# A change to a kernel

A Trainium2 kernel in Tile for eight cores. Each change is traced through the code before it is run; then its result is given, and at the end why.

## The inputs

From the reference program:

~~~python
D_MODEL = 1024
BATCH = 1
SEQ = 512
DEPTH = 2
CHUNK = 64
MEM_LEN = 256
Q_BLOCK = 128
RMS_EPS = 1e-6
NEG_INF = -1e30
FOX_HEAD_DIM = 64
FOX_HEADS = (D_MODEL // 2) // FOX_HEAD_DIM
DIFF_QK_DIM = 64
DIFF_V_DIM = 2 * DIFF_QK_DIM
DIFF_HEADS = (D_MODEL // 2) // DIFF_V_DIM
ATTN_IN_WIDTH = 3 * FOX_HEADS * FOX_HEAD_DIM + FOX_HEADS + DIFF_HEADS * (4 * DIFF_QK_DIM + DIFF_V_DIM)
MLSTM_HEADS = 4
MLSTM_V_DIM = D_MODEL // MLSTM_HEADS
MLSTM_QK_DIM = MLSTM_V_DIM // 2
MLSTM_CONV = 4
MLSTM_IN_WIDTH = 2 * MLSTM_HEADS * MLSTM_QK_DIM + 2 * MLSTM_HEADS * MLSTM_V_DIM + 2 * MLSTM_HEADS
XATTN_HEADS = 4
XATTN_HEAD_DIM = D_MODEL // XATTN_HEADS
D_FF = 256 * math.ceil(8 * D_MODEL / 3 / 256)
FFN_CONV = 3
N_EVEN = (DEPTH + 1) // 2
N_ODD = DEPTH // 2
kernel_name = "fox_diff_mlstm_convffn_hybrid"
~~~

The reference program's inputs, by name, type and shape, before any split over the cores:

~~~text
x: bfloat16 [1, 512, 1024]
mem: bfloat16 [1, 256, 1024]
mix_norm: bfloat16 [2, 1024]
xattn_norm: bfloat16 [2, 1024]
mem_norm: bfloat16 [2, 1024]
ffn_norm: bfloat16 [2, 1024]
attn_w_in: bfloat16 [1, 1024, 3080]
attn_fox_bf: bfloat16 [1, 8]
diff_lq1: bfloat16 [1, 64]
diff_lk1: bfloat16 [1, 64]
diff_lq2: bfloat16 [1, 64]
diff_lk2: bfloat16 [1, 64]
diff_subln: bfloat16 [1, 128]
attn_w_out: bfloat16 [1, 1024, 1024]
mlstm_w_in: bfloat16 [1, 1024, 3080]
mlstm_conv_qk: bfloat16 [1, 4, 1024]
mlstm_b_i: bfloat16 [1, 4]
mlstm_b_f: bfloat16 [1, 4]
mlstm_head_norm: bfloat16 [1, 1024]
mlstm_w_out: bfloat16 [1, 1024, 1024]
xattn_wq: bfloat16 [2, 1024, 1024]
xattn_wkv: bfloat16 [2, 1024, 2048]
xattn_wo: bfloat16 [2, 1024, 1024]
ffn_w_up: bfloat16 [2, 1024, 5632]
ffn_conv_w: bfloat16 [2, 3, 5632]
ffn_conv_b: bfloat16 [2, 5632]
ffn_w_down: bfloat16 [2, 2816, 1024]
final_norm: bfloat16 [1024]
~~~

## The kernel

This version passes the check below. Parts that the changes do not touch are left out, as marked.

~~~python
import math
import numpy as np
import concourse.bass as bass
from concourse import mybir
BF = mybir.dt.bfloat16
F32 = mybir.dt.float32
HF = mybir.dt.float16
A = mybir.AluOpType
ACT = mybir.ActivationFunctionType
AX = mybir.AxisListType
G8 = [list(range(8))]
EPS = 1e-6
S = 512
KT = 8
NEG = -1e30
LAM0 = 0.8 - 0.6 * math.exp(0.0)
def input_shard_spec():
    return {"ffn_w_down": (None, ("core_a", "core_b", "hbm"), None)}
def kernel(tc, ins, outs):
    nc = tc.nc
    V, SC, PE, GP, SP = nc.vector, nc.scalar, nc.tensor, nc.gpsimd, nc.sync
    from contextlib import ExitStack
    es = ExitStack()
    with es:
# ... lines 25 to 28 left out
        tp = es.enter_context(tc.sbuf_pool(name="tmp", bufs=2))
# ... lines 30 to 34 left out
        EPE, EACT, EDVE = mybir.EngineType.PE, mybir.EngineType.Activation, mybir.EngineType.DVE
        def ps(shape, dt=F32):
            return pp.tile(shape, dt, name="ps", tag="ps")
        def warm(n):
            w = ps([128, S])
            for _ in range(n):
                PE.matmul(w[:], ones[:, 0:128], ones[:], start=True, stop=True)
        trib = cp.tile([128, 512], BF, name="trib")
        ones = cp.tile([128, 512], BF, name="ones")
        V.memset(ones[:], 1.0)
        ident_f = cp.tile([128, 128], F32, name="ident_f")
        GP.memset(ident_f[:], 0.0)
        GP.affine_select(out=ident_f[:], in_=ident_f[:], compare_op=A.not_equal, fill=1.0, base=0,
                         pattern=[[-1, 128]], channel_multiplier=1)
        ident = cp.tile([128, 128], BF, name="ident")
        V.tensor_copy(ident[:], ident_f[:])
        ident_h = cp.tile([128, 128], HF, name="ident_h")
        V.tensor_copy(ident_h[:], ident_f[:])
        tri = cp.tile([128, 512], F32, name="tri")
        GP.memset(tri[:], -1.0)
        GP.affine_select(out=tri[:], in_=tri[:], compare_op=A.is_ge, fill=0.0, base=0,
                         pattern=[[1, 512]], channel_multiplier=-1)
        V.tensor_copy(trib[:], tri[:])
        epsc = cp.tile([128, 1], F32, name="epsc")
        V.memset(epsc[:], EPS)
        l16c = cp.tile([128, 1], F32, name="l16c")
        V.memset(l16c[:], math.log(1.0 / 16))
        l08c = cp.tile([128, 1], F32, name="l08c")
        V.memset(l08c[:], math.log(1.0 - LAM0))
        le2c = cp.tile([128, 1], F32, name="le2c")
        V.memset(le2c[:], math.log(EPS / 2))
        maskF = cp.tile([128, 128], BF, name="maskF")
        GP.memset(maskF[:], 0.0)
        GP.affine_select(out=maskF[:], in_=maskF[:], compare_op=A.is_ge, fill=NEG, base=0,
                         pattern=[[-1, 128]], channel_multiplier=1)
        maskT = cp.tile([128, 128], F32, name="maskT")
        GP.memset(maskT[:], 0.0)
        GP.affine_select(out=maskT[:], in_=maskT[:], compare_op=A.is_ge, fill=NEG, base=0,
                         pattern=[[1, 128]], channel_multiplier=-1)
        maskD = cp.tile([128, 128], BF, name="maskD")
        V.memset(maskD[:], 0.0)
        V.memset(maskD[0:64, 64:128], NEG)
        vv = ap_.tile([128, 4, 256], F32, name="vv")
        V.memset(vv[:, :, 0:128], 0.0)
        qkF = [ap_.tile([65, S], F32, name=f"qkF{j}") for j in range(2)]
        qkD = [ap_.tile([128, S], F32, name=f"qkD{j}") for j in range(2)]
        V.memset(qkF[0][64:65, :], 1.0)
        gpk = cp.tile([8, 128], BF, name="gpk")
        xb = [ap_.tile([128, 2, 1024], BF, name=f"xb{c}", tag=f"send{c}") for c in range(2)]
# ... lines 84 to 87 left out
        def wslice(name, l, col, n, tile_ap, eng=SP):
            return eng.dma_start(out=tile_ap, in_=ins[name][l, :, bass.ds(col, n)].rearrange("(k p) c -> p k c", p=128))
        win = wp.tile([128, 8, 449], BF, name="win", tag="win")
# ... lines 91 to 95 left out
        wht = wb.tile([128, 2, 8, 449], HF, name="wht", tag="wbA")
        wkh = wb.tile([128, 2, 8, 256], HF, name="wkh", tag="wbB")
        whh, whlo = wht[:, 0], wht[:, 1].bitcast(BF)
        whl = [whh, whlo]
        pack = cp.tile([80, 128], BF, name="pack")
        V.memset(pack[:], 0.0)
        pack2 = cp.tile([16, 128], BF, name="pack2")
        V.memset(pack2[:], 0.0)
        cpk = cp.tile([16, 384], BF, name="cpk")
        V.memset(cpk[:], 0.0)
        mem = ap_.tile([128, 2, 1024], BF, name="mem", tag="hT")
        SP.dma_start(out=mem[:], in_=ins["mem"][0].rearrange("(b p) d -> p b d", p=128))
        wkv = []
        for l in range(2):
            t = wp.tile([128, 8, 256], BF, name=f"wkv{l}")
# ... lines 111 to 113 left out
        foxb = cp.tile([128, 1], BF, name="foxb")
        GP.dma_start(out=foxb[:], in_=ins["attn_fox_bf"][0, bass.ds(pid, 1)].partition_broadcast(128))
        for i, n in enumerate(["mix_norm", "mem_norm", "xattn_norm", "ffn_norm"]):
            GP.dma_start(out=pack[16 * i:16 * i + 16, :], in_=ins[n].rearrange("l (k p) -> (l k) p", p=128))
        GP.dma_start(out=pack[64:72, :], in_=ins["final_norm"].rearrange("(k p) -> k p", p=128))
        GP.dma_start(out=pack[72:73, :], in_=ins["diff_subln"][:, :])
        lamv = cp.tile([128, 4, 64], BF, name="lamv")
        for i, n in enumerate(["diff_lq1", "diff_lk1", "diff_lq2", "diff_lk2"]):
            GP.dma_start(out=lamv[:, i, :], in_=ins[n][0].partition_broadcast(128))
        ifb = cp.tile([128, 2], BF, name="ifb")
        GP.dma_start(out=ifb[:, 0:1], in_=ins["mlstm_b_i"][0, bass.ds(hid, 1)].partition_broadcast(128))
        GP.dma_start(out=ifb[:, 1:2], in_=ins["mlstm_b_f"][0, bass.ds(hid, 1)].partition_broadcast(128))
# ... lines 126 to 130 left out
        GP.dma_start(out=pack2[0:4, :], in_=ins["mlstm_conv_qk"][0, :, bass.ds(hid * 128, 128)])
        GP.dma_start(out=pack2[4:8, :], in_=ins["mlstm_conv_qk"][0, :, bass.ds(512 + hid * 128, 128)])
        GP.dma_start(out=pack2[8:9, :], in_=ins["mlstm_head_norm"][:, bass.ds(pid * 128, 128)])
        def after(dma, inst):
            tc.add_manual_dep(dma.ins, inst.ins.name,
                              mybir.DependencyInfo(mybir.DependencyClass.Sync, mybir.DependencyReason.DATA),
                              reason="keep weight loads clear of the exchanges")
        dmas, mlw = {}, {}
        def big(name, src, tag):
            t = wb.tile([128, 8, 1024], BF, name=name, tag=tag)
            dmas[name] = SP.dma_start(out=t[:], in_=src.rearrange("(k p) c -> p k c", p=128))
            return t
        xwq, xwo, wup, wdn = [None, None], [None, None], [None, None], [None, None]
        def load_up(l):
            wup[l] = wp.tile([128, 8, 704], BF, name=f"wup{l}", tag="wup")
            return [wslice("ffn_w_up", l, pid * 352, 352, wup[l][:, :, 0:352]),
                    wslice("ffn_w_up", l, 2816 + pid * 352, 352, wup[l][:, :, 352:704])]
        def load_down(l):
            wdn[l] = wp.tile([128, 3, 1024], BF, name=f"wdn{l}", tag="wdnn")
            return [SP.dma_start(out=wdn[l][:, 0:2, :], in_=ins["ffn_w_down"][l, 0:256, :].rearrange("(k p) c -> p k c", p=128)),
                    SP.dma_start(out=wdn[l][0:96, 2, :], in_=ins["ffn_w_down"][l, 256:352, :])]
        def rstd_small(ss, n, eng=V):
            r = tp.tile([128, 1], F32, name="rs", tag="rs", bufs=8)
            SC.activation(r[:], ss, ACT.Ln, scale=1.0 / n, bias=epsc[:])
            SC.activation(r[:], r[:], ACT.Exp, scale=-0.5)
            return r
        hl = [(e, k) for e in range(2) for k in range(8)]
        rss = cp.tile([128, 4], F32, name="rss")
        xT = [ap_.tile([128, 4, 512], BF, name=f"xT{c}", tag=f"every{c}") for c in range(2)]
        def weight_split(k, a, b):
            SC.activation(whh[:, k, a:b], win[:, k, a:b], ACT.Copy, scale=g0[:, k:k + 1])
            V.scalar_tensor_tensor(whlo[:, k, a:b], win[:, k, a:b], g0[:, k:k + 1], whh[:, k, a:b], A.mult, A.subtract)
        with tc.manual_schedule(engines={EPE, EACT, EDVE}):
            warm(8)
            for b in range(4):
                junk = tp.tile([128, 1024], BF, name="junk", tag="T2", bufs=7)
                SC.activation(junk[:], xb[b // 2][:, b % 2, :], ACT.Square, accum_out=rss[:, b:b + 1])
                pt = ps([128, 8, 128], BF)
                for k in range(8):
# ... lines 170 to 174 left out
            g0 = cp.tile([128, 8], F32, name="g0")
# ... lines 176 to 178 left out
            warm(4)
            SC.activation(rss[:], rss[:], ACT.Ln, scale=1.0 / 1024, bias=epsc[:])
            SC.activation(rss[:], rss[:], ACT.Exp, scale=-0.5)
            rcb = tp.tile([128, 4, 128], F32, name="rcb", tag="T2", bufs=7)
            V.tensor_copy(rcb[:], rss[:].unsqueeze(2).to_broadcast([128, 4, 128]))
            rb = tp.tile([128, S], F32, name="rb", tag="T2", bufs=7)
# ... lines 185 to 197 left out
            for t, a, b in ((qkD, 64, 128), (qkF, 0, 64)):
                for j in range(2):
                    qk_done = V.scalar_tensor_tensor(t[j][a:b, :], pj[j][a:b, :], 1.0 if j else 0.125, rb[a:b, :], A.mult, A.mult)
        es.enter_context(tc.manual_schedule(engines={EPE}))
        def proj(lhs_fn, m=128, src=None, last=False):
            p = ps([128, S])
            for k in range(8):
                mm = PE.matmul(p[0:m, :], lhs_fn(k), src(k), start=(k == 0), stop=(k == 7))
            return (p, mm) if last else p
# ... lines 207 to 210 left out
        def load_early():
            xwo[0] = big("xwo0", ins["xattn_wo"][0], "wbA")
            load_up(0)
        zc = cp.tile([128, 4], F32, name="zc")
        lz = cp.tile([128, 4], F32, name="lz")
        lzh = cp.tile([128, 4], HF, name="lzh")
        lzl = cp.tile([128, 4], BF, name="lzl")
        foxb_f = cp.tile([128, 1], F32, name="foxb_f")
        with tc.issue_after(qk_done.ins):
            V.tensor_copy(foxb_f[:], foxb[:])
        zlast = [None]
        def values(b):
            p = ps([128, 193])
            for i, (e, k) in enumerate(hl):
                PE.matmul(p[:], xT[k // 4][:, k % 4, b * 128:(b + 1) * 128], whl[e][:, k, 256:449], start=(i == 0), stop=(i == 15))
            zlast[0] = V.tensor_scalar(zc[:, b:b + 1], p[:, 192:193], rss[:, b:b + 1], foxb_f[:], A.mult, A.add)
            SC.activation(vv[:, b, bass.ds(par * 64, 64)], p[:, 0:64], ACT.Copy, scale=rss[:, b:b + 1])
            SC.activation(vv[:, b, 128:256], p[:, 64:192], ACT.Copy, scale=rss[:, b:b + 1])
        def log_forget():
            SC.activation(lz[:], zc[:], ACT.Abs)
            SC.activation(lz[:], lz[:], ACT.Exp, scale=-1.0)
            SC.activation(lz[:], lz[:], ACT.Ln, bias=1.0)
            V.scalar_tensor_tensor(lz[:], zc[:], 0.0, lz[:], A.min, A.subtract)
            V.tensor_copy(lzh[:], lz[:])
            V.tensor_tensor(lzl[:], lz[:], lzh[:], A.subtract)
        def forget_row():
            Fps = ps([65, S])
            for b in range(4):
                for t in (lzh, lzl):
                    PE.matmul(Fps[64:65, b * 128:], t[:, b:b + 1], trib[:, 0:S - b * 128], start=(b == 0 and t is lzh),
                              stop=(b == 3 and t is lzl), skip_group_check=True)
            SC.copy(qkF[1][64:65, :], Fps[64:65, :])
        def exchange(out, inp, **kw):
            with tc.collective(replica_groups=G8, shared_outs=[out[:]], sems=1) as cc:
                (recv,) = cc.sems
                inc = cc.remote_dma_broadcast_einops(out[:], inp[:], remote_sem=recv, **kw)
                cc.wait_inc(recv, inc, acquire=[out[:]])
        def exchange2(outs2, inps, early=False, **kw):
            with tc.collective(replica_groups=G8, shared_outs=[o[:] for o in outs2], sems=2) as cc:
                incs = []
                for o, i, sem in zip(outs2, inps, cc.sems):
                    incs.append(cc.remote_dma_broadcast_einops(o[:], i[:], remote_sem=sem, **kw))
                    if early:
                        cc.wait_inc(sem, incs[-1], acquire=[o[:]])
                if not early:
                    for o, sem, inc in zip(outs2, cc.sems, incs):
                        cc.wait_inc(sem, inc, acquire=[o[:]])
        def attention():
            ops, sps, Ps, PTs, orc = {}, {}, {}, {}, {}
            def logits(i, h):
                n = (i + 1) * 128
                sp_ = ps([128, S])
                a, b = [t[64:128] for t in qkD] if h else [t[:] for t in qkF]
                PE.matmul(sp_[:, 0:n], a[:, i * 128:n], b[:, 0:n], start=True, stop=False)
                PE.matmul(sp_[:, i * 128:n], ident[:], (maskD if h else maskF)[:], start=False, stop=True)
                sps[i, h] = sp_
            def softmax(i, h):
                n = (i + 1) * 128
                sp_ = sps.pop((i, h))
                nm = tp.tile([128, 1], F32, name="nm", tag="nm", bufs=4)
                P = tp.tile([128, S], F32, name="P", tag="T2", bufs=7)
                sm = tp.tile([128, 1], F32, name="sm", tag="sm", bufs=4)
                V.tensor_reduce(nm[:], sp_[:, 0:n], AX.X, A.max, negate=True)
                SC.activation(P[:, 0:n], sp_[:, 0:n], ACT.Exp, bias=nm[:], accum_out=sm[:])
                V.reciprocal(sm[:], sm[:])
                Ps[i, h] = P
                return V.tensor_scalar(P[:, 0:n], P[:, 0:n], sm[:], None, A.mult)
            def transp(i, h):
                n = (i + 1) * 128
                P = Ps.pop((i, h))
                tps = ps([128, S])
                for j in range(i + 1):
                    PE.transpose(tps[:, j * 128:(j + 1) * 128], P[:, j * 128:(j + 1) * 128], ident_f[:])
                PT = tp.tile([128, S], F32, name="PT", tag="T2", bufs=7)
                if i % 2:
                    SC.copy(PT[:, 0:n], tps[:, 0:n])
                else:
                    V.tensor_copy(PT[:, 0:n], tps[:, 0:n])
                PTs[i, h] = PT
            def pv(i, h):
                PT = PTs.pop((i, h))
# ... lines 292 to 296 left out
                if i == 0:
                    oT = ap_.tile([128, S], F32, name=f"oT{h}", tag=f"oT{h}")
                    SC.copy(oT[:, 0:256], ops[h][:, 0:256])
                    V.tensor_copy(oT[:, 256:512], ops[h][:, 256:512])
                    orc[h] = ap_.tile([128, 8, 64], F32, name=f"orc{h}", tag=f"orc{h}")
                    exchange(orc[h], oT, rearrange="R p (S t) -> S p R t")
            def begin(i, h):
                logits(i, h)
                return softmax(i, h)
# ... lines 306 to 342 left out
            with tc.manual_schedule(engines={EDVE, EACT}):
                pv(0, 0)
                dd, dsq = diff_combine(orc[1])
                def mid():
                    orcF = orc[0]
                    V.tensor_tensor(ff[:], orcF[:, 0::2, :], orcF[:, 1::2, :], A.add)
                    V.tensor_copy(fh[:], ff[:])
                    V.tensor_tensor(fl[:], ff[:], fh[:], A.subtract)
                    diff_finish(dd, dsq)
                mem_kv(0, mid)
# ... lines 353 to 355 left out
        memT = ap_.tile([128, 8, 256], BF, name="memT")
        pk = cp.tile([128, 80], F32, name="pk")
        pk2 = cp.tile([128, 16], F32, name="pk2")
# ... lines 359 to 363 left out
        cwf = cp.tile([128, 3, 16], F32, name="cwf")
        def transpose_small():
            pk_ps = ps([128, 80], BF)
            PE.transpose(pk_ps[:], pack[:], ident[0:80, 0:80])
            V.tensor_copy(pk[:], pk_ps[:])
        def transpose_taps():
            pk2_ps = ps([128, 16], BF)
            PE.transpose(pk2_ps[:], pack2[:], ident[0:16, 0:16])
            V.tensor_copy(pk2[:], pk2_ps[:])
            cw_ps = ps([128, 3, 16], BF)
            for m in range(3):
                PE.transpose(cw_ps[:, m, :], cpk[:, m * 128:(m + 1) * 128], ident[0:16, 0:16])
            V.tensor_copy(cwf[:], cw_ps[:])
        mss = cp.tile([128, 2], F32, name="mss")
        mrb = tp.tile([128, 256], F32, name="mrb", tag="T1", bufs=7)
        wkl = ap_.tile([128, 8, 128], BF, name="wkl")
        def mem_prepare():
            for b in range(2):
                junk = tp.tile([128, 1024], BF, name="junk", tag="T2", bufs=7)
                SC.activation(junk[:], mem[:, b, :], ACT.Square, accum_out=mss[:, b:b + 1])
                pt = ps([128, 8, 128], BF)
                for k in range(8):
                    PE.transpose(pt[:, k, :], mem[:, b, k * 128:(k + 1) * 128], ident[:])
                V.tensor_copy(memT[:, :, b * 128:(b + 1) * 128], pt[:])
            SC.activation(mss[:], mss[:], ACT.Ln, scale=1.0 / 1024, bias=epsc[:])
            SC.activation(mss[:], mss[:], ACT.Exp, scale=-0.5)
        def mem_rstd():
            rc2 = tp.tile([128, 2, 128], F32, name="rc2", tag="T1", bufs=7)
            V.tensor_copy(rc2[:], mss[:].unsqueeze(2).to_broadcast([128, 2, 128]))
            mps = ps([128, 256])
            for b in range(2):
                PE.transpose(mps[:, b * 128:(b + 1) * 128], rc2[:, b, :], ident_f[:])
            SC.copy(mrb[:], mps[:])
        def mem_weights(l):
            if 1:
                for k in range(8):
                    g = g_mem(l)[:, k:k + 1]
                    GP.tensor_scalar(wkh[:, l, k, :], wkv[l][:, k, :], g, None, A.mult)
        def mem_remainder(inst):
            with tc.issue_after(inst.ins):
                for k in range(8):
                    V.scalar_tensor_tensor(wkl[:, k, :], wkv[0][:, k, 0:128], g_mem(0)[:, k:k + 1], wkh[:, 0, k, 0:128], A.mult, A.subtract)
        kvs = []
        def mem_kv(l, mid=None):
            if l == 0:
                send = tp.tile([128, 384], F32, name="kvsend", tag="kvsend", bufs=1)
                send_k, send_v = send[:, 0:256], send[:, 256:384].bitcast(HF)
            else:
                send = tp.tile([128, 512], HF, name="kvsend1", tag="kvsend", bufs=1)
                send_k, send_v = send[:, 0:256], send[:, 256:512]
            p = ps([128, 256])
            lhs = [wkh[:, l, k, 0:128] for k in range(8)] + ([wkl[:, k, :] for k in range(8)] if l == 0 else [])
            for i, w in enumerate(lhs):
                PE.matmul(p[:], w, memT[:, i % 8, :], start=(i == 0), stop=(i == len(lhs) - 1))
            V.tensor_tensor(send_k, p[:], mrb[:], A.mult)
            if mid:
                mid()
            p = ps([128, 2, 128])
            for mt in range(2):
                for k in range(8):
                    PE.matmul(p[:, mt, :], memT[:, k, mt * 128:(mt + 1) * 128], wkh[:, l, k, 128:256],
                              start=(k == 0), stop=(k == 7))
                SC.activation(send_v[:, mt * 128:(mt + 1) * 128], p[:, mt, :], ACT.Copy, scale=mss[:, mt:mt + 1])
            kv = ap_.tile([128, 8, 384 if l == 0 else 512], F32 if l == 0 else HF, name=f"kv{l}")
            exchange(kv, send, repeat="R p f -> S p R f")
            if l == 0:
                kvs.append((lambda r, kv=kv: kv[:, r, 0:256],
                            lambda r, a, b, kv=kv: kv[:, r, 256:384].bitcast(HF)[:, a:b]))
            else:
                kvs.append((lambda r, kv=kv: kv[:, r, 0:256], lambda r, a, b, kv=kv: kv[:, r, 256 + a:256 + b]))
        nlam = cp.tile([128, 1], F32, name="nlam")
        def diff_lambda():
            pr = tp.tile([128, 2, 64], F32, name="lampr", tag="jk")
            V.tensor_tensor(pr[:], lamv[:, 0::2, :], lamv[:, 1::2, :], A.mult)
            ls = tp.tile([128, 2], F32, name="lams", tag="lams")
            V.tensor_reduce(ls[:], pr[:], AX.X, A.add)
            SC.activation(ls[:], ls[:], ACT.Exp)
            V.tensor_scalar(nlam[:], ls[:, 1:2], ls[:, 0:1], LAM0, A.subtract, A.subtract)
        dn = tp.tile([128, 4, 64], HF, name="dn", tag="dn", bufs=1)
        dl = tp.tile([128, 4, 64], BF, name="dl", tag="dl", bufs=1)
        def diff_combine(orcD):
            dd = tp.tile([128, 4, 64], F32, name="dd", tag="T1", bufs=7)
            V.scalar_tensor_tensor(dd[:], orcD[:, 1::2, :], nlam[:], orcD[:, 0::2, :], A.mult, A.add)
            dsq = tp.tile([128, 4, 64], BF, name="dsq", tag="T1", bufs=7)
            SC.activation(dsq[:], dd[:], ACT.Square)
            return dd, dsq
        def diff_finish(dd, dsq):
            dps = ps([128, 256])
            PE.matmul(dps[:], ones[:, 0:128], dsq[:].rearrange("p a b -> p (a b)"), start=True, stop=True)
            drs = tp.tile([128, 4, 64], F32, name="drs", tag="T1", bufs=7)
            SC.activation(drs[:], dps[:].rearrange("p (a b) -> p a b", a=4), ACT.Ln, scale=1.0 / 128, bias=epsc[:])
            SC.activation(drs[:], drs[:], ACT.Exp, scale=-0.5, bias=l08c[:])
            dnf = tp.tile([128, 4, 64], F32, name="dnf", tag="T1", bufs=7)
            V.scalar_tensor_tensor(dnf[:], dd[:], pk[:, 72:73], drs[:], A.mult, A.mult)
            V.tensor_copy(dn[:], dnf[:])
            V.tensor_tensor(dl[:], dnf[:], dn[:], A.subtract)
        ff = tp.tile([128, 4, 64], F32, name="ff", tag="T1", bufs=7)
        fh = tp.tile([128, 4, 64], HF, name="fh", tag="dg", bufs=1)
        fl = tp.tile([128, 4, 64], BF, name="fl", tag="dg2", bufs=1)
        orc = attention()
        xres = ap_.tile([128, 8, 64], F32, name="xres0", tag="xres", bufs=2)
        for c in range(2):
            GP.tensor_copy(xres[:, 4 * c:4 * c + 4], xT[c][:, :, bass.ds(pid * 64, 64)])
        def bc(ap, n=64):
            return ap.unsqueeze(2).to_broadcast([128, 8, n])
        def newres(old, y_ps):
            r = ap_.tile([128, 8, 64], F32, name="xres", tag="xres", bufs=2)
            V.tensor_tensor(r[:], old[:], y_ps[:].rearrange("p (a b) -> p a b", a=8), A.add)
            return r
        def squares(xr):
            sq = tp.tile([128, 8, 64], BF, name="sq", tag="T1", bufs=7)
            for c in range(2):
                SC.activation(sq[:, 4 * c:4 * c + 4], xr[:, 4 * c:4 * c + 4], ACT.Square)
            return sq
        def sumsq_rstd(sq, extra=None):
            p = ps([128, 64])
            for k in range(8):
                PE.matmul(p[:], ones[:, 0:128], sq[:, k, :], start=(k == 0), stop=(k == 7))
            rs = tp.tile([128, 64], F32, name="rsb", tag="rsb")
            SC.activation(rs[:], p[:], ACT.Ln, scale=1.0 / 1024, bias=epsc[:])
            SC.activation(rs[:], rs[:], ACT.Exp, scale=-0.5, bias=l16c[:] if extra else 0.0)
            return rs
        def rsb(rs):
            return rs[:].unsqueeze(1).to_broadcast([128, 8, 64])
        def normed(xr, gain, dt=HF):
            t = tp.tile([128, 8, 64], F32, name="tg", tag="T2", bufs=7)
            for c in range(2):
                sl = slice(4 * c, 4 * c + 4)
                V.tensor_tensor(t[:, sl], xr[:, sl], gain[:, sl].unsqueeze(2).to_broadcast([128, 4, 64]), A.mult)
            rs = sumsq_rstd(squares(xr))
            o = [tp.tile([128, 4, 64], dt, name=f"xn{c}", tag="Th", bufs=4) for c in range(2)]
            for c in range(2):
                normed_last[0] = V.tensor_tensor(o[c][:], t[:, 4 * c:4 * c + 4], rs[:].unsqueeze(1).to_broadcast([128, 4, 64]), A.mult)
            return o
        normed_last = [None]
        def token_local(l, xr, ksrc):
            yps = [ps([128, 4, 64]), ps([128, 4, 64])]
            for c in range(2):
                for i, (lf, rhs) in enumerate(ksrc):
                    for o in range(4):
                        mm = PE.matmul(yps[c][:, o, :], lf(4 * c + o), rhs, start=(i == 0 and o == 0),
                                       stop=(i == len(ksrc) - 1), skip_group_check=True)
            if l == 0:
                mlw["wout1"] = big("wout1", ins["mlstm_w_out"][0], "wbC")
                after(dmas["wout1"], mm)
                mw = wp.tile([128, 8, 384], BF, name="mw", tag="win")
# ... lines 510 to 514 left out
            x1 = ap_.tile([128, 8, 64], F32, name="xres", tag="xres", bufs=2)
            t = tp.tile([128, 8, 64], HF, name="tq", tag="T1", bufs=7)
            ts = [t]
            if l == 0:
                tf = tp.tile([128, 8, 64], F32, name="tqf", tag="T2", bufs=7)
                tl = tp.tile([128, 8, 64], BF, name="tql", tag="T1", bufs=7)
                ts.append(tl)
            sq = tp.tile([128, 8, 64], BF, name="sq", tag="T1", bufs=7)
            for c in range(2):
                sl = slice(4 * c, 4 * c + 4)
                V.tensor_tensor(x1[:, sl], xr[:, sl], yps[c][:], A.add)
                V.tensor_tensor((tf if l == 0 else t)[:, sl], x1[:, sl], g_xat(l)[:, sl].unsqueeze(2).to_broadcast([128, 4, 64]), A.mult)
                if l == 0:
                    SC.copy(t[:, sl], tf[:, sl])
                    V.tensor_tensor(tl[:, sl], tf[:, sl], t[:, sl], A.subtract)
                SC.activation(sq[:, sl], x1[:, sl], ACT.Square)
            qps = [ps([128, 4, 64]), ps([128, 4, 64])]
            def qproj(u, c, oh):
                for k in range(4 * c, 4 * c + 4):
                    for o in range(4):
                        ot = 4 * oh + o
                        PE.matmul(qps[oh][:, o, :], xwq[l][:, k, ot * 128:(ot + 1) * 128], u[:, k, :],
                                  start=(k == 0 and o == 0 and u is ts[0]), stop=(k == 7 and u is ts[-1]), skip_group_check=True)
            for u in ts:
                for oh in range(2):
                    qproj(u, 0, oh)
            rs = sumsq_rstd(sq, 1.0 / 16)
            xq = tp.tile([128, 8, 64], F32 if l == 0 else HF, name="xq", tag="T2", bufs=7)
            for oh in range(2):
                for u in ts:
                    qproj(u, 1, oh)
                V.tensor_tensor(xq[:, 4 * oh:4 * oh + 4], qps[oh][:], rs[:].unsqueeze(1).to_broadcast([128, 4, 64]), A.mult)
            kK, kV = kvs[l]
            warm(1)
            nm = tp.tile([128, 2], F32, name="nm2", tag="nm2")
            P = tp.tile([128, 2, 256], F32, name="xP", tag="T2", bufs=7)
            Pn = tp.tile([128, 2, 256], HF, name="xPn", tag="T1", bufs=7)
            sm = tp.tile([128, 2], F32, name="sm2", tag="sm2")
            for hh in range(2):
                lg = ps([128, 256])
                for dt in range(2):
                    for g in range(2):
                        rr = (hh * 2 + g) * 2 + dt
                        PE.matmul(lg[g * 64:(g + 1) * 64, :], xq[:, rr, :], kK(rr), start=(dt == 0), stop=(dt == 1))
                V.tensor_reduce(nm[:, hh:hh + 1], lg[:], AX.X, A.max, negate=True)
                SC.activation(P[:, hh, :], lg[:], ACT.Exp, bias=nm[:, hh:hh + 1], accum_out=sm[:, hh:hh + 1])
                V.reciprocal(sm[:, hh:hh + 1], sm[:, hh:hh + 1])
                V.tensor_scalar(Pn[:, hh, :], P[:, hh, :], sm[:, hh:hh + 1], None, A.mult)
            warm(3 if l == 0 else 5)
            PT = tp.tile([128, 2, 2, 128], HF, name="xPT", tag="T1", bufs=7)
            for hh in range(2):
                tps = ps([128, 2, 128], HF)
                for mt in range(2):
                    PE.transpose(tps[:, mt, :], Pn[:, hh, mt * 128:(mt + 1) * 128], ident_h[:])
                (SC.copy if hh else V.tensor_copy)(PT[:, hh], tps[:])
            warm(1)
            xo = tp.tile([128, 8, 64], HF, name="xo", tag="T1", bufs=7)
            for hh in range(2):
                op = ps([128, 4, 64])
                for g in range(2):
                    for dt in range(2):
                        rr = (hh * 2 + g) * 2 + dt
                        for mt in range(2):
                            PE.matmul(op[:, rr % 4, :], kV(rr, mt * 128, (mt + 1) * 128),
                                      PT[:, hh, mt, g * 64:(g + 1) * 64], start=(mt == 0), stop=(mt == 1))
                (SC.copy if hh else V.tensor_copy)(xo[:, 4 * hh:4 * hh + 4], op[:])
            warm(1)
            x2 = ap_.tile([128, 8, 64], F32, name="xres", tag="xres", bufs=2)
            for c in range(2):
                yp = ps([128, 4, 64])
                for k in range(8):
                    for o in range(4):
                        ot = 4 * c + o
                        PE.matmul(yp[:, o, :], xwo[l][:, k, ot * 128:(ot + 1) * 128], xo[:, k, :], start=(k == 0 and o == 0),
                                  stop=(k == 7), skip_group_check=True)
                V.tensor_tensor(x2[:, 4 * c:4 * c + 4], x1[:, 4 * c:4 * c + 4], yp[:], A.add)
            return x2
        def gather_norm(xr, gain, hook=None):
            xn = normed(xr, gain)
            ev = [ap_.tile([128, 8, 256], HF, name=f"every{c}", tag=f"every{c}") for c in range(2)]
            exchange2(ev, xn, repeat="R p k t -> S p R (k t)")
            if hook:
                hook()
            warm(4 if hook else 11)
            return ev
        def esrc(ev):
            v = [e[:].rearrange("p r (k t) -> p r k t", k=4) for e in ev]
            return lambda k: v[k // 4][:, :, k % 4, :]
        def ln_table(after):
            with tc.issue_after(after.ins):
                SC.preload_act_table_set("natural_log_exp_and_others")
        def ffn(l, xr):
            every = gather_norm(xr, g_ffn(l), hook=(lambda: mem_kv(1)) if l == 0 else None)
            src = esrc(every)
            hT = ap_.tile([128, 3, S], HF, name="hT", tag="hT")
            xn = ap_.tile([128, 8, 64], F32, name="xres", tag="xres", bufs=2)
            mt = [(0, 128), (1, 128), (2, 96)]
            sends = [ap_.tile([128, 8, 4, 64], HF, name="send", tag=f"send{c}") for c in range(2)]
            def up(m, n, kk, pu, a=0, b=8):
                for h in range(2):
                    c0 = h * 352 + m * 128
                    for k in range(*kk):
                        mm = PE.matmul(pu[h][0][0:n, a * 64 - pu[h][1]:b * 64 - pu[h][1]], wup[l][:, k, c0:c0 + n], src(k)[:, a:b], start=(k == 0), stop=(k == 7))
                return mm
            def conv(m, n, pu, a, b, edge=None):
                us = []
                for h in range(2):
                    p, o = pu[h]
                    c = tp.tile([128, S], F32, name="ca", tag="T2", bufs=7)
                    if edge:
                        SC.copy(edge[h][0][0:n, 0:2], p[0:n, b - 2:b])
                    w = lambda t: cwf[0:n, m, 8 * l + 3 * h + t:8 * l + 3 * h + t + 1]
                    SC.activation(c[0:n, a:b], p[0:n, a - o:b - o], ACT.Identity, bias=cwf[0:n, m, 8 * l + 6 + h:8 * l + 7 + h], scale=w(2))
                    for d in (1, 2):
                        f = max(a, d)
                        V.scalar_tensor_tensor(c[0:n, f:b], p[0:n, f - d - o:b - d - o], w(2 - d), c[0:n, f:b], A.mult, A.add)
                    us.append(c)
                gl = tp.tile([128, S], F32, name="gl", tag="T2", bufs=7)
                g = SC.activation(gl[0:n, a:b], us[0][0:n, a:b], ACT.Gelu_apprx_tanh)
                (V if m == 2 else GP).tensor_tensor(hT[0:n, m, a:b], gl[0:n, a:b], us[1][0:n, a:b], A.mult)
                return g
            def down(ft, p, ms):
                for m in ms:
                    n = mt[m][1]
                    PE.matmul(p[:], wdn[l][0:n, m, ft * 128:(ft + 1) * 128], hT[0:n, m, :], start=(m == 0), stop=(m == 2))
            with tc.manual_schedule(engines={EACT, EDVE}):
                for m, n in mt:
                    if m < 2:
                        pu = [(ps([128, S]), 0), (ps([128, S]), 0)]
# ... lines 644 to 658 left out
                for ft in range(8):
                    if ft < 6:
                        down(ft, pd[ft], (2,))
                    else:
                        pd.append(ps([128, S]))
                        down(ft, pd[ft], (0, 1, 2))
                    c, f = ft // 4, ft % 4
# ... lines 666 to 668 left out
            recvs = [ap_.tile([128, 8, 256], HF, name="recv", tag=f"every{c}") for c in range(2)]
            exchange2(recvs, sends, rearrange="R p S f t -> S p R (f t)")
            warm(4)
            for c in range(2):
                yp = ps([128, 4, 64])
                for r in range(8):
                    PE.matmul(yp[:].rearrange("p a b -> p (a b)"), ident[:], recvs[c][:, r, :], start=(r == 0), stop=(r == 7))
                V.tensor_tensor(xn[:, 4 * c:4 * c + 4], xr[:, 4 * c:4 * c + 4], yp[:], A.add)
            return xn
        def load_mlstm(inst):
            wvg = ap_.tile([128, 8, 130], BF, name="wvg", tag="wkl")
            after(wslice("mlstm_w_in", 0, 1024 + pid * 128, 128, wvg[:, :, 0:128]), inst)
            after(wslice("mlstm_w_in", 0, 2048 + hid, 1, wvg[:, :, 128:129]), inst)
            after(wslice("mlstm_w_in", 0, 2052 + hid, 1, wvg[:, :, 129:130]), inst)
            xwq[1] = big("xwq1", ins["xattn_wq"][1], "wbB")
            after(dmas["xwq1"], inst)
            mlw.update(wvg=wvg)
# ... lines 686 to 690 left out
        ifb_f = cp.tile([128, 2], F32, name="ifb_f")
        GP.tensor_copy(ifb_f[:], ifb[:])
        hg = cp.tile([128, 1], F32, name="hg")
        GP.tensor_scalar(hg[:], pk2[:, 8:9], 0.5, None, A.mult)
        ev1 = gather_norm(x3, g_mix(1))
        xs1 = esrc(ev1)
        dgc = ap_.tile([128, 8, 128], BF, name="dgc", tag="memT")
        with tc.issue_after(normed_last[0].ins):
            for t in range(8):
                V.tensor_scalar(dgc[:, t, :], ident[:], pk2[:, t:t + 1], None, A.mult)
        gp_ = ps([128, 4, 2])
        qk_ps = [ps([128, S]), ps([128, S])]
        def qk_half(c, j):
            for k in range(4 * c, 4 * c + 4):
                mm = PE.matmul(qk_ps[j][:], mw[:, k, j * 128:(j + 1) * 128], xs1(k), start=(k == 0), stop=(k == 7))
            return mm
        def gates(c):
            for k in range(4 * c, 4 * c + 4):
                for r in range(8):
                    g_ = PE.matmul(gp_[64 * (r % 2):64 * (r % 2) + 64, r // 2, :],
                                   ev1[c][:, r, (k % 4) * 64:(k % 4) * 64 + 64], wvg[:, k, 128:130],
                                   start=(k == 0 and r < 2), stop=(k == 7), skip_group_check=True)
            return g_
        qk_half(0, 0)
# ... lines 715 to 723 left out
        zc1 = cp.tile([128, 4], F32, name="zc1")
        ucol = cp.tile([128, 4], F32, name="ucol")
        lf1 = cp.tile([128, 4], F32, name="lf1")
        lfp = cp.tile([128, 4], F32, name="lfp")
        GP.memset(lfp[:, 0:1], 0.0)
        nfc = cp.tile([128, 4], F32, name="nfc")
        mv = ap_.tile([128, 4, 128], HF, name="mv", tag="oT1")
        Mb = ap_.tile([128, S], F32, name="Mb", tag="qkD1")
        gate = ap_.tile([128, S], F32, name="gate", tag="qkD0")
        dfl = ap_.tile([128, S], F32, name="dfl", tag="vv")
        snd = ap_.tile([128, 2, S], BF, name="snd", tag="oT0")
        qk = [ap_.tile([128, S], HF, name=f"mqk{j}", tag=f"orc{j}") for j in range(2)]
        mds, Es, ths, Ajs, cvs = {}, {}, [], {}, []
        def mask_cols(j):
            mds[j] = tp.tile([128, 128], F32, name="md", tag="jk")
            V.tensor_tensor(mds[j][:], maskT[:], Mb[:, j * 128:(j + 1) * 128], A.subtract)
        def weights(j, diag, rest):
            t0 = j * 128
            if diag:
                Es[j] = tp.tile([128, S], HF, name="E", tag="T1", bufs=7)
                SC.activation(Es[j][:, t0:t0 + 128], mds[j][:], ACT.Exp, bias=ucol[:, j:j + 1])
            if rest and j < 3:
                SC.activation(Es[j][:, t0 + 128:], Mb[:, t0 + 128:], ACT.Exp, bias=ucol[:, j:j + 1], scale=-1.0)
        def tanh(j):
            th = tp.tile([128, S], F32, name="th", tag="T2", bufs=7)
            SC.activation(th[:], cvs[j][:], ACT.Tanh, scale=0.5)
            ths.append(th)
        def silu(j):
            V.scalar_tensor_tensor(qk[j][:], ths[j][:], 1.0, cvs[j][:], A.add, A.mult)
        def half_proj(p, w, c):
            for k in range(4 * c, 4 * c + 4):
                PE.matmul(p[:], w[:, k], xs1(k), start=(k == 0), stop=(k == 7))
        def conv4(j, pre):
            cv = ps([128, S])
            for t in (3, 2, 1, 0):
                d = 3 - t
                PE.matmul(cv[:, d:], dgc[:, 4 * j + t, :], pre[:, 0:S - d], start=(t == 3), stop=(t == 0),
                          skip_group_check=True)
            cvs.append(cv)
        def scores(j):
            t0 = j * 128
            V.scalar_tensor_tensor(Ajs[j][:, t0:], sps[j][:, t0:], qks, Es[j][:, t0:], A.mult, A.mult)
        def accumulate(j):
            t0 = j * 128
            for g in range(j // 2, 2):
                a, b = max(t0, g * 256), g * 256 + 256
                PE.matmul(nd[g][:, 0, a - g * 256:], mv[:, j, :], Ajs[j][:, a:b], start=(j == 0), stop=(j == 2 * g + 1),
                          skip_group_check=True)
                PE.matmul(nd[g][:, 1, a - g * 256:], ones[:, 0:128], Ajs[j][:, a:b], start=False, stop=(j == 2 * g + 1),
                          skip_group_check=True)
        with tc.manual_schedule(engines={EACT, EDVE}):
            V.tensor_scalar(zc1[:], gp_[:, :, 1], ifb_f[:, 1:2], None, A.add)
            V.tensor_scalar(ucol[:], gp_[:, :, 0], ifb_f[:, 0:1], None, A.add)
            SC.activation(lf1[:], zc1[:], ACT.Abs)
            SC.activation(lf1[:], lf1[:], ACT.Exp, scale=-1.0)
            SC.activation(lf1[:], lf1[:], ACT.Ln, bias=1.0)
            SC.preload_act_table_set("exp_and_others")
            V.scalar_tensor_tensor(lf1[:], zc1[:], 0.0, lf1[:], A.min, A.subtract)
            V.tensor_tensor_scan(lfp[:, 1:4], ones[:, 0:3], lf1[:, 0:3], 0.0, A.mult, A.add)
            nF = ps([128, 4])
            PE.matmul(nF[:], tri[:, 0:128], lf1[:], start=True, stop=False)
            PE.matmul(nF[:], tri[:, 128:256], lfp[:], start=False, stop=True)
            pres = [tp.tile([128, S], HF, name="pre", tag="T1", bufs=7) for _ in range(2)]
            V.tensor_copy(pres[0][:], qk_ps[0][:])
            SC.copy(pres[1][:], qk_ps[1][:])
            V.tensor_tensor(ucol[:], ucol[:], nF[:], A.add)
            ucb = tp.tile([128, 4, 128], F32, name="ucb", tag="T2", bufs=7)
            V.tensor_copy(ucb[:], ucol[:].unsqueeze(2).to_broadcast([128, 4, 128]))
            V.tensor_copy(nfc[:], nF[:])
            nfb = tp.tile([128, 4, 128], F32, name="nfb", tag="T2", bufs=7)
            GP.tensor_copy(nfb[:], nfc[:].unsqueeze(2).to_broadcast([128, 4, 128]))
            v_ps = ps([128, S])
            conv4(0, pres[0])
            ub = ps([128, S])
            for b in range(4):
                PE.transpose(ub[:, b * 128:(b + 1) * 128], ucb[:, b, :], ident_f[:])
            V.tensor_tensor_scan(Mb[:], ones[:], ub[:], 0.0, A.mult, A.max)
            conv4(1, pres[1])
            half_proj(v_ps, wvg[:, :, 0:128], 0)
            half_proj(v_ps, wvg[:, :, 0:128], 1)
            tanh(0)
            mask_cols(0)
            mask_cols(1)
            silu(0)
            weights(0, True, False)
            tanh(1)
            silu(1)
            weights(0, False, True)
            vT = tp.tile([128, S], HF, name="vT", tag="T1", bufs=7)
            SC.copy(vT[:], v_ps[:])
            sps = []
            for j in range(4):
                t0 = j * 128
                sp_ = ps([128, S])
                PE.matmul(sp_[:, t0:], qk[1][:, t0:t0 + 128], qk[0][:, t0:], start=True, stop=True)
                sps.append(sp_)
                Ajs[j] = (ap_.tile([128, S], BF, name="Aj", tag=f"qkF{j}") if j < 2 else
                          tp.tile([128, S], BF, name="Aj", tag="T1", bufs=7))
            nFb = ps([128, S])
            for b in range(4):
                PE.transpose(nFb[:, b * 128:(b + 1) * 128], nfb[:, b, :], ident_f[:])
            weights(1, True, True)
            mask_cols(2)
            scores(0)
            mv_ps = ps([128, 4, 128], HF)
            for b in range(4):
                PE.transpose(mv_ps[:, b, :], vT[:, b * 128:(b + 1) * 128], ident_h[:])
            V.tensor_copy(mv[:], mv_ps[:])
            weights(2, True, True)
            mask_cols(3)
            weights(3, True, False)
            scores(1)
            og_ps = ps([128, S])
            half_proj(og_ps, mw[:, :, 256:384], 0)
            half_proj(og_ps, mw[:, :, 256:384], 1)
            V.tensor_tensor(dfl[:], nFb[:], Mb[:], A.subtract)
            V.tensor_scalar(dfl[:], dfl[:], 27.0, None, A.min)
            SC.activation(gate[:], og_ps[:], ACT.Tanh, scale=0.5)
            SC.activation(dfl[:], dfl[:], ACT.Exp, scale=2.0, bias=le2c[:])
            nd = [ps([128, 2, 256]) for _ in range(2)]
            accumulate(0)
            scores(2)
            accumulate(1)
            scores(3)
            V.tensor_scalar(gate[:], gate[:], 1.0, hg[:], A.add, A.mult)
            accumulate(2)
            accumulate(3)
            nsq = tp.tile([128, S], BF, name="nsq", tag="T1", bufs=7)
            d1 = tp.tile([128, S], F32, name="d1", tag="T2", bufs=7)
            s2s = []
            for g in range(2):
                a, b = g * 256, g * 256 + 256
                SC.activation(nsq[:, a:b], nd[g][:, 0, :], ACT.Square)
                s2 = ps([128, 256])
                PE.matmul(s2[:], ones[:, 0:128], nsq[:, a:b], start=True, stop=True)
                s2s.append(s2)
                SC.activation(d1[:, a:b], nd[g][:, 1, :], ACT.Square, scale=math.sqrt(EPS / 2))
                V.tensor_tensor(snd[:, 0, a:b], nd[g][:, 0, :], gate[:, a:b], A.mult)
            for g in range(2):
                a, b = g * 256, g * 256 + 256
                V.tensor_tensor(d1[:, a:b], d1[:, a:b], dfl[:, a:b], A.max)
                V.scalar_tensor_tensor(snd[:, 1, a:b], s2s[g][:], 1.0 / 256, d1[:, a:b], A.mult, A.add)
            SC.preload_act_table_set("natural_log_exp_and_others")
        orc1 = ap_.tile([128, 8, 2, 64], BF, name="orc1", tag="orc")
        exchange(orc1, snd, rearrange="R p h (S t) -> S p R h t")
        warm(11)
        hrs = tp.tile([128, 4, 64], F32, name="hrs", tag="T1", bufs=7)
        V.tensor_tensor(hrs[:], orc1[:, 0::2, 1, :], orc1[:, 1::2, 1, :], A.add)
        SC.activation(hrs[:], hrs[:], ACT.Ln)
        SC.activation(hrs[:], hrs[:], ACT.Exp, scale=-0.5)
        hn = tp.tile([128, 4, 2, 64], HF, name="hn", tag="T1", bufs=7)
        for j in range(2):
            V.tensor_tensor(hn[:, :, j, :], orc1[:, j::2, 0, :], hrs[:], A.mult)
        ksrc = [((lambda ot, r=r: wout1[:, r, ot * 128:(ot + 1) * 128]), hn[:, r // 2, r % 2, :]) for r in range(8)]
        x4 = token_local(1, x3, ksrc)
        x5 = ffn(1, x4)
        t = tp.tile([128, 8, 64], HF, name="tg", tag="T2", bufs=7)
        sq = tp.tile([128, 8, 64], BF, name="sq", tag="T1", bufs=7)
        rp = ps([64, 1])
        pts = []
        for c in range(2):
            sl = slice(4 * c, 4 * c + 4)
            V.tensor_tensor(t[:, sl], x5[:, sl], g_fin[:, sl].unsqueeze(2).to_broadcast([128, 4, 64]), A.mult)
            SC.activation(sq[:, sl], x5[:, sl], ACT.Square)
            pt = ps([64, 4, 128], HF)
            for k in range(4):
                PE.matmul(rp[:], sq[:, 4 * c + k, :], ones[:, 0:1], start=(c == 0 and k == 0), stop=(c == 1 and k == 3))
            for k in range(4):
                PE.transpose(pt[:, k, :], t[:, 4 * c + k, :], ident_h[:])
            pts.append(pt)
        rs = cp.tile([64, 1], F32, name="rsf")
        SC.activation(rs[:], rp[:], ACT.Ln, scale=1.0 / 1024, bias=epsc[0:64])
        SC.activation(rs[:], rs[:], ACT.Exp, scale=-0.5)
        fos, fes = [], []
        for c in range(2):
            fo = ap_.tile([64, 512], BF, name=f"fo{c}", tag=f"oT{c}")
            if c == 0:
                V.tensor_scalar(fo[:], pts[c][:].rearrange("p a b -> p (a b)"), rs[:], None, A.mult)
            else:
                SC.activation(fo[:], pts[c][:].rearrange("p a b -> p (a b)"), ACT.Copy, scale=rs[:])
            fos.append(fo)
            fes.append(wb.tile([64, 8, 512], BF, name=f"fe{c}", tag="wbAC"[0:2] + "AC"[c]))
        exchange2(fes, fos, repeat="R p f -> S p R f")
# ... lines 907 to 909 left out
~~~

## The check

Each version is built for the chip and then run in the instruction-level simulator with its race detector on. The run must end, and the outputs must be finite and agree with the reference within bounds. A version can fail by a data race, a semaphore race, a deadlock, NaN or inf, wrong values, a read of memory that it has not written, or a refusal by the build. The simulator fills memory that was never written with NaN and refuses most reads of bytes that still belong to an earlier tile. Tile gives a tile its slot at its first write; tiles of one tag take their slots in the order in which the code first writes them, while other ready work may be reordered; a deadlock over slots is found when the kernel is built.

## Change 1, to the kernel above

~~~diff
--- before.py
+++ after.py
@@ -418,12 +418,12 @@
             V.tensor_tensor(send_k, p[:], mrb[:], A.mult)
             if mid:
                 mid()
-            p = ps([128, 2, 128])
             for mt in range(2):
+                p = ps([128, 128])
                 for k in range(8):
-                    PE.matmul(p[:, mt, :], memT[:, k, mt * 128:(mt + 1) * 128], wkh[:, l, k, 128:256],
+                    PE.matmul(p[:], memT[:, k, mt * 128:(mt + 1) * 128], wkh[:, l, k, 128:256],
                               start=(k == 0), stop=(k == 7))
-                SC.activation(send_v[:, mt * 128:(mt + 1) * 128], p[:, mt, :], ACT.Copy, scale=mss[:, mt:mt + 1])
+                SC.activation(send_v[:, mt * 128:(mt + 1) * 128], p[:], ACT.Copy, scale=mss[:, mt:mt + 1])
             kv = ap_.tile([128, 8, 384 if l == 0 else 512], F32 if l == 0 else HF, name=f"kv{l}")
             exchange(kv, send, repeat="R p f -> S p R f")
             if l == 0:
@@ -833,36 +833,38 @@
             mask_cols(3)
             weights(3, True, False)
             scores(1)
+            scores(2)
+            scores(3)
+            nd = [ps([128, 2, 256]) for _ in range(2)]
             og_ps = ps([128, S])
             half_proj(og_ps, mw[:, :, 256:384], 0)
+            accumulate(0)
+            accumulate(1)
             half_proj(og_ps, mw[:, :, 256:384], 1)
-            V.tensor_tensor(dfl[:], nFb[:], Mb[:], A.subtract)
-            V.tensor_scalar(dfl[:], dfl[:], 27.0, None, A.min)
-            SC.activation(gate[:], og_ps[:], ACT.Tanh, scale=0.5)
-            SC.activation(dfl[:], dfl[:], ACT.Exp, scale=2.0, bias=le2c[:])
-            nd = [ps([128, 2, 256]) for _ in range(2)]
-            accumulate(0)
-            scores(2)
-            accumulate(1)
-            scores(3)
-            V.tensor_scalar(gate[:], gate[:], 1.0, hg[:], A.add, A.mult)
             accumulate(2)
             accumulate(3)
             nsq = tp.tile([128, S], BF, name="nsq", tag="T1", bufs=7)
-            d1 = tp.tile([128, S], F32, name="d1", tag="T2", bufs=7)
+            d1 = [tp.tile([128, 256], F32, name="d1", tag="T2", bufs=7) for _ in range(2)]
             s2s = []
+            def squares(g):
+                SC.activation(nsq[:, g * 256:g * 256 + 256], nd[g][:, 0, :], ACT.Square)
+                s2 = ps([128, 256])
+                PE.matmul(s2[:], ones[:, 0:128], nsq[:, g * 256:g * 256 + 256], start=True, stop=True)
+                s2s.append(s2)
+                SC.activation(d1[g][:], nd[g][:, 1, :], ACT.Square, scale=math.sqrt(EPS / 2))
+            V.tensor_tensor(dfl[:], nFb[:], Mb[:], A.subtract)
+            V.tensor_scalar(dfl[:], dfl[:], 27.0, None, A.min)
+            squares(0)
+            SC.activation(gate[:], og_ps[:], ACT.Tanh, scale=0.5)
+            SC.activation(dfl[:], dfl[:], ACT.Exp, scale=2.0, bias=le2c[:])
+            V.tensor_scalar(gate[:], gate[:], 1.0, hg[:], A.add, A.mult)
+            squares(1)
             for g in range(2):
-                a, b = g * 256, g * 256 + 256
-                SC.activation(nsq[:, a:b], nd[g][:, 0, :], ACT.Square)
-                s2 = ps([128, 256])
-                PE.matmul(s2[:], ones[:, 0:128], nsq[:, a:b], start=True, stop=True)
-                s2s.append(s2)
-                SC.activation(d1[:, a:b], nd[g][:, 1, :], ACT.Square, scale=math.sqrt(EPS / 2))
-                V.tensor_tensor(snd[:, 0, a:b], nd[g][:, 0, :], gate[:, a:b], A.mult)
-            for g in range(2):
-                a, b = g * 256, g * 256 + 256
-                V.tensor_tensor(d1[:, a:b], d1[:, a:b], dfl[:, a:b], A.max)
-                V.scalar_tensor_tensor(snd[:, 1, a:b], s2s[g][:], 1.0 / 256, d1[:, a:b], A.mult, A.add)
+                GP.tensor_tensor(d1[g][:], d1[g][:], dfl[:, g * 256:g * 256 + 256], A.max)
+            V.tensor_tensor(snd[:, 0, 0:256], nd[0][:, 0, :], gate[:, 0:256], A.mult)
+            V.scalar_tensor_tensor(snd[:, 1, 0:256], s2s[0][:], 1.0 / 256, d1[0][:], A.mult, A.add)
+            V.tensor_tensor(snd[:, 0, 256:512], nd[1][:, 0, :], gate[:, 256:512], A.mult)
+            V.scalar_tensor_tensor(snd[:, 1, 256:512], s2s[1][:], 1.0 / 256, d1[1][:], A.mult, A.add)
             SC.preload_act_table_set("natural_log_exp_and_others")
         orc1 = ap_.tile([128, 8, 2, 64], BF, name="orc1", tag="orc")
         exchange(orc1, snd, rearrange="R p h (S t) -> S p R h t")
~~~

### Trace

1. The hunks in order.
 - mem_kv: `p = ps([128, 2, 128])` becomes one `ps([128, 128])` for each `mt`. It touches tag "ps", `send_v`, `mss` and `wkh`.
 - mLSTM block, first half: `scores(2)` and `scores(3)` move up. `nd` is named before `og_ps`, and `accumulate(0)` and `accumulate(1)` go between the two og halves. The `dfl` and `gate` instructions move down. It touches tags "ps" and T1, and the orders of PE, ACT and DVE.
 - mLSTM block, second half: `d1` becomes two `[128, 256]` F32 tiles of tag T2. A new `def squares(g)` holds the square and sum work.
 - The tail: the max moves to GP, and the four `snd` writes are interleaved by g.

2. mem_kv. For mt=0, eight matmuls write a fresh `p` with start at k=0 and stop at k=7, and ACT reads it into `send_v[:, 0:128]`. For mt=1, a second tile feeds `send_v[:, 128:256]`. Could an early `first_mm` damage the other half? The halves formerly shared a bank in sequence; now each is its own tile, and the PSUM page of the Trainium skill states that clearing is limited to the bank of the output. Could the extra slot block? The mt=0 tile waits only for one ACT read of a finished group, which depends on nothing later. `p[:]` is [128,128], and so is the `send_v` slice. For l=0, `send_v` is 128 F32 words bitcast to 256 HF, so 128:256 is in range. This hunk closes.

3. PSUM slots in the mLSTM block. First writes on PE run `sps[0..3]`, `nFb`, `mv_ps`, `og_ps`, `nd[0]`, `nd[1]`, s2, s2. Although `nd` is named before `og_ps`, the slot comes at first write, so `og_ps` comes first. Could `nd[1]` wait on a release that waits on `nd`? On DVE the order is `scores(0)`, the `mv` copy, `mask_cols(3)`, `scores(1)`, `scores(2)`, `scores(3)`, then the two `dfl` instructions. The scores need `sps`, `Es` and `qks`, none of which need `nd`. So all four `sps` tiles and `mv_ps` can be released without `nd`. What remains is `nFb`, `og_ps`, `nd[0]`, `nd[1]` and two s2 tiles, six in all. The pool's `bufs` line is left out; no circular wait through these tiles appears.

4. T1 slots, with `bufs=7`. First writes: pres0, pres1, E0, vT, E1, E2, E3, then Aj2 (`scores(2)`), Aj3 (`scores(3)`), nsq. Aj2 is the eighth and needs one release: pres0 is last read by `conv4(0, ...)`, early on PE. Aj3 needs another, for which pres1 serves after `conv4(1, ...)`. nsq needs a third: E0 is last read by `scores(0)`. All three readers precede the new tile without needing it. The T1 order did not change, since Aj2 and Aj3 already came before nsq. No cycle there.

5. Accumulation. For g=0, j=0 and j=1 write `nd[0]`, with stop at `j == 2 * g + 1` = 1. For g=1, j=0 to 3 write `nd[1]`, with stop at j=3. Do the og matmuls of half 0 and half 1 around `accumulate(0)` and `accumulate(1)` disturb the bits? `og_ps` is a different tile, hence a different bank, and its k=4..7 matmuls carry no start. The trip for g=1, j=0 starts once on `nd[1][:, 0, ...]`, then the second matmul uses `start=False` onto cleared bits in the other columns. Untouched.

6. ACT and DVE order at the end. ACT: two squares of `nd[0]`, Tanh of `og_ps`, Exp of `dfl`, two squares of `nd[1]`. DVE: two `dfl`, `gate`, four `snd`. `squares(0)` needs `accumulate(1)`, hence `scores(1)`, which DVE issues earlier. `gate` needs Tanh, which needs og half 1. The s2 matmul of g=0 follows `accumulate(3)` on PE and needs nsq from ACT, whose inputs are complete. No loop of waits.

7. GP operands. `GP.tensor_tensor(d1[g][:], d1[g][:], dfl[:, ...], A.max)` takes F32 SBUF tiles only: `d1` is from `tp` and `dfl` from `ap_`. The GPSIMD rule against PSUM, stated in the PSUM page of the Trainium skill, is not touched. `d1[g]` is fully written by the ACT square, columns 0..255, before it is read. Shapes match at 256 columns.

8. New names. `squares` is a new definition; does the name already exist? Yes: `def squares(xr):` stands earlier in the same `with es:` block of `kernel`, builds `sq` and ends with `return sq`. Python's `with` opens no scope, so `def squares(g):` inside `with tc.manual_schedule(engines={EACT, EDVE}):` binds the same local variable of `kernel`. `normed` is a nested function that reads the name as a free variable: `rs = sumsq_rstd(squares(xr))`. It therefore gets whichever function the variable holds at the time of the call.

9. Which calls come after the rebinding? `ev1 = gather_norm(x3, g_mix(1))` runs before it and receives the old function. `squares(0)` and `squares(1)` use the new one as intended. Then `x4 = token_local(1, x3, ksrc)` computes its own `sq` inline in its printed lines. Next comes `x5 = ffn(1, x4)`, whose first line is `every = gather_norm(xr, g_ffn(l), ...)`, and that runs `xn = normed(xr, gain)`. `normed` first emits its two gain multiplications, then evaluates `squares(xr)` with `xr` = x4, a `[128, 8, 64]` tile.

10. Does that call survive? The new body begins `nsq[:, g * 256:g * 256 + 256]` with g a tile object, where an integer is required for the slice, and `nd[g]` indexes a Python list with a tile. Even if the multiplication were accepted, the list index `nd[g]` on the same line could not be. The body also has no return, so `sumsq_rstd(None)` would fail at `sq[:, k, :]`. Every way through raises a Python error while the kernel is being traced, before any schedule or simulation exists.

11. The remaining places. `nsq`, `nd`, `s2s` and `d1` are defined before the two intended calls and are not bound again in printed lines. `snd` is fully written: both planes, columns 0:256 and 256:512.

12. Weighing. The reordering and slot questions closed in steps 3 to 6, and the GP move in step 7. The name collision of steps 8 to 10 does not depend on schedule, and it is met while the program is being constructed. The forecast is that the kernel cannot be built: the second-layer `normed` call reaches the wrong `squares` and stops with an exception.

Verdict before the run: the build refuses it (chance of passing: 3 in 100).

### Result

The version was refused by the build.

~~~text
AssertionError: tensor_tensor on nc.gpsimd: max with in0 dt.float32, in1 dt.float32 and out dt.float32 has no Pool-engine datapath: with a floating-point out the Pool engine runs only pow, or add, subtract and mult on floating-point inputs (neuron-cc: NCC_IBIR766 "the Pool engine only supports pow/add/subtract/mult for float TensorTensor", or NCC_IXCG966 / NCC_IXCG083 when in0 is a 32- or 64-bit integer); use nc.vector.tensor_tensor
~~~

## Trying a fix

The message rejects a `max` on `nc.gpsimd` with `in0`, `in1` and `out` all float32, because the Pool engine runs only pow, add, subtract and mult there. The line is `GP.tensor_tensor(d1[g][:], d1[g][:], dfl[:, g * 256:g * 256 + 256], A.max)`, which the change moved from V; step 7 checked memory and shape but not the operation. The repair has to put this maximum on an engine that has it, and V had it before. Other printed GP arithmetic uses `A.mult`. The build stopped here, so the later `normed` call in `ffn(1, x4)`, which would meet the rebinding of `squares` found in steps 8 to 10, was never reached. The new helper needs its own name; renaming it touches three lines only.

~~~diff
--- before.py
+++ after.py
@@ -847,5 +847,5 @@
             d1 = [tp.tile([128, 256], F32, name="d1", tag="T2", bufs=7) for _ in range(2)]
             s2s = []
-            def squares(g):
+            def nd_squares(g):
                 SC.activation(nsq[:, g * 256:g * 256 + 256], nd[g][:, 0, :], ACT.Square)
                 s2 = ps([128, 256])
@@ -855,11 +855,11 @@
             V.tensor_tensor(dfl[:], nFb[:], Mb[:], A.subtract)
             V.tensor_scalar(dfl[:], dfl[:], 27.0, None, A.min)
-            squares(0)
+            nd_squares(0)
             SC.activation(gate[:], og_ps[:], ACT.Tanh, scale=0.5)
             SC.activation(dfl[:], dfl[:], ACT.Exp, scale=2.0, bias=le2c[:])
             V.tensor_scalar(gate[:], gate[:], 1.0, hg[:], A.add, A.mult)
-            squares(1)
+            nd_squares(1)
             for g in range(2):
-                GP.tensor_tensor(d1[g][:], d1[g][:], dfl[:, g * 256:g * 256 + 256], A.max)
+                V.tensor_tensor(d1[g][:], d1[g][:], dfl[:, g * 256:g * 256 + 256], A.max)
             V.tensor_tensor(snd[:, 0, 0:256], nd[0][:, 0, :], gate[:, 0:256], A.mult)
             V.scalar_tensor_tensor(snd[:, 1, 0:256], s2s[0][:], 1.0 / 256, d1[0][:], A.mult, A.add)
~~~

V ran this float32 maximum in the kernel that passes, and `normed` again finds the `squares` that returns `sq`. Both maxima now sit in the manual DVE order after `gate` and before the `snd` writes. They wait for ACT squares that need only `accumulate(3)`, whose scores DVE issues earlier, so no circular wait arises. The tags need releases that come from earlier readers. What remains is a slot count resting on left-out pool lines, a small risk. Chance of passing: 89 in 100.

The patched version passed the check.

The pass (the patched version was not run on a chip) confirms both mends together, neither alone. The patch cures the fault and gives up only the move of the maximum to Pool; each maximum could also stand after its `snd[:, 0, ...]` product. "ACT squares that need only `accumulate(3)`" is false: the `nd[0]` square needs `accumulate(1)`, and both maxima also wait for the Exp of `dfl`. The slot count rested on left-out pool lines.

## Why change 1 failed

The deciding rule comes from the message: a Pool tensor_tensor with a floating-point out has no maximum. The GPSIMD page of the Trainium skill lists add, mul and max together, as elementwise work to put on VectorE rather than on GPSIMD.

Before the change, `V.tensor_tensor(d1[:, a:b], d1[:, a:b], dfl[:, a:b], A.max)` kept this operator on the Vector engine.

The line is traced before `x5 = ffn(1, x4)`, so it stops the build ahead of the `normed` call that would meet the rebound `squares`.

On a chip. The build refuses this version, so no program exists and nothing reaches a chip.

The trace in hindsight. The forecast was right, but by a wrong cause. Step 7 decided it: it checked memory, dtype and shape of the Pool operands and left the operator `A.max` untested. Step 12 is false in "the GP move in step 7" being closed, and in "the second-layer `normed` call reaches the wrong `squares` and stops with an exception": the build stopped earlier, at the Pool maximum.

The rebinding of `squares` in steps 8 to 10 follows from the code, but the first error hid it, and no run showed it alone. The patched version does not have it, since it uses `nd_squares`. Its pass, with the same early scores and split `d1`, supports steps 3 to 5, and step 6 except that its DVE list gains the two maxima between `gate` and the `snd` writes. Step 3 rested on a left-out `bufs` line.

To carry over. When an elementwise instruction moves from the Vector engine to the Pool engine, check its operator and dtypes as well as its memories: the message allows a float tensor_tensor there only pow, add, subtract and mult.
